# Moving the low-part split of the following section's fourth weight unit from GpSimd to the Vector engine, and its high-part split earlier on the Scalar engine

A Trainium2 kernel in raw Bass, reviewed for correctness before it was run.

## The reference

~~~python
import math
import jax, jax.numpy as jnp
from jax import lax
import numpy as np
D_MODEL = 1024
BATCH = 1
SEQ = 256
DEPTH = 4
N_MIXERS = 3
N_META = 16
BLOCK_Q = 128
RMS_EPS = 1e-6
SB_HEADS = 8
SB_HEAD_DIM = D_MODEL // SB_HEADS
SB_SCALE = 1.0 / math.sqrt(SB_HEAD_DIM)
MLA_HEADS = 8
MLA_NOPE_DIM = 128
MLA_ROPE_DIM = 64
MLA_V_DIM = 128
MLA_Q_RANK = 3 * D_MODEL // 8
MLA_KV_RANK = D_MODEL // 4
MLA_SCALE = 1.0 / math.sqrt(MLA_NOPE_DIM + MLA_ROPE_DIM)
ROPE_THETA = 10000.0
RW_HEAD_DIM = 64
RW_HEADS = D_MODEL // RW_HEAD_DIM
RW_DECAY_LORA = 64
RW_A_LORA = 64
RW_GATE_LORA = 160
RW_LN_EPS = 64e-5
D_FF = ((8 * D_MODEL // 3 + 127) // 128) * 128
N_SB = (DEPTH + 2) // 3
N_MLA = (DEPTH + 1) // 3
N_RWKV = DEPTH // 3
kernel_name = 'hybrid_sb_mla_rwkv7_macaron'
def _rmsnorm(x, g):
    xf = x.astype(jnp.float32)
    y = xf * lax.rsqrt(jnp.mean(xf * xf, axis=-1, keepdims=True) + RMS_EPS)
    return (y * g.astype(jnp.float32)).astype(x.dtype)
def _swiglu(h, w_in, w_out):
    gate, up = jnp.split(h @ w_in, 2, axis=-1)
    return (jax.nn.silu(gate) * up) @ w_out
def _query_blocks(length):
    blocks = [(0, N_META)]
    for q0 in range(N_META, length, BLOCK_Q):
        blocks.append((q0, min(BLOCK_Q, length - q0)))
    return blocks
def _block_sweep(q, k, v, block_fn):
    outs = []
    for q0, tq in _query_blocks(q.shape[2]):
        tk = q0 + tq
        outs.append(block_fn(q[:, :, q0:q0 + tq], k[:, :, :tk], v[:, :, :tk], q0))
    return jnp.concatenate(outs, axis=2)
def _stick_breaking_block(qb, kp, vp, q0):
    tq, tk = qb.shape[2], kp.shape[2]
    nkb = -(-tk // BLOCK_Q)
    pad = nkb * BLOCK_Q - tk
    kp = jnp.pad(kp, ((0, 0), (0, 0), (0, pad), (0, 0)))
    vp = jnp.pad(vp, ((0, 0), (0, 0), (0, pad), (0, 0)))
    z = jnp.einsum('bhqd,bhkd->bhqk', qb, kp).astype(jnp.float32)
    valid = jnp.arange(nkb * BLOCK_Q)[None, :] < (q0 + jnp.arange(tq))[:, None]
    log_1m = jnp.where(valid, -jax.nn.softplus(z), 0.0)
    lb = log_1m.reshape(log_1m.shape[0], log_1m.shape[1], tq, nkb, BLOCK_Q)
    idx = jnp.arange(BLOCK_Q)
    incl = (idx[:, None] >= idx[None, :]).astype(jnp.float32)
    within = jnp.einsum('bhqnk,kj->bhqnj', lb, incl)
    bidx = jnp.arange(nkb)
    later = (bidx[:, None] > bidx[None, :]).astype(jnp.float32)
    carry = jnp.einsum('bhqn,nm->bhqm', within[..., 0], later)
    r = (within + carry[..., None]).reshape(z.shape)
    a = jnp.where(valid, jnp.exp(z + r), 0.0)
    return jnp.einsum('bhqk,bhkd->bhqd', a.astype(vp.dtype), vp)
def _softmax_block(qb, kp, vp, q0):
    tq, tk = qb.shape[2], kp.shape[2]
    z = jnp.einsum('bhqd,bhkd->bhqk', qb, kp).astype(jnp.float32) * MLA_SCALE
    valid = jnp.arange(tk)[None, :] <= (q0 + jnp.arange(tq))[:, None]
    p = jax.nn.softmax(jnp.where(valid, z, -jnp.inf), axis=-1)
    return jnp.einsum('bhqk,bhkd->bhqd', p.astype(vp.dtype), vp)
def _stick_breaking_mixer(h, w_in, w_out):
    b, l, _ = h.shape
    qkv = (h @ w_in).reshape(b, l, 3, SB_HEADS, SB_HEAD_DIM)
    qkv = jnp.transpose(qkv, (2, 0, 3, 1, 4))
    q = qkv[0] * jnp.asarray(SB_SCALE, qkv.dtype)
    o = _block_sweep(q, qkv[1], qkv[2], _stick_breaking_block)
    return jnp.transpose(o, (0, 2, 1, 3)).reshape(b, l, SB_HEADS * SB_HEAD_DIM) @ w_out
def _rope(t, pos):
    half = t.shape[-1] // 2
    inv_freq = ROPE_THETA ** (-jnp.arange(half, dtype=jnp.float32) / half)
    ang = pos.astype(jnp.float32)[:, None] * inv_freq[None, :]
    cos = jnp.cos(ang)[None, :, None, :]
    sin = jnp.sin(ang)[None, :, None, :]
    tf = t.astype(jnp.float32)
    t1, t2 = tf[..., :half], tf[..., half:]
    return jnp.concatenate([t1 * cos - t2 * sin, t1 * sin + t2 * cos], axis=-1).astype(t.dtype)
def _mla_mixer(h, w_in, q_norm, kv_norm, w_uq, w_ukv, w_out):
    b, l, _ = h.shape
    c = h @ w_in
    c_q = c[..., :MLA_Q_RANK]
    c_kv = c[..., MLA_Q_RANK:MLA_Q_RANK + MLA_KV_RANK]
    k_rope = c[..., MLA_Q_RANK + MLA_KV_RANK:]
    pos = jnp.arange(l)
    q = (_rmsnorm(c_q, q_norm) @ w_uq).reshape(b, l, MLA_HEADS, MLA_NOPE_DIM + MLA_ROPE_DIM)
    kv = (_rmsnorm(c_kv, kv_norm) @ w_ukv).reshape(b, l, MLA_HEADS, MLA_NOPE_DIM + MLA_V_DIM)
    q = jnp.concatenate([q[..., :MLA_NOPE_DIM], _rope(q[..., MLA_NOPE_DIM:], pos)], axis=-1)
    k_rope = jnp.broadcast_to(_rope(k_rope[:, :, None, :], pos), (b, l, MLA_HEADS, MLA_ROPE_DIM))
    k = jnp.concatenate([kv[..., :MLA_NOPE_DIM], k_rope], axis=-1)
    v = kv[..., MLA_NOPE_DIM:]
    o = _block_sweep(jnp.transpose(q, (0, 2, 1, 3)), jnp.transpose(k, (0, 2, 1, 3)),
                     jnp.transpose(v, (0, 2, 1, 3)), _softmax_block)
    return jnp.transpose(o, (0, 2, 1, 3)).reshape(b, l, MLA_HEADS * MLA_V_DIM) @ w_out
def _rwkv7_scan(r, w, k, v, a, bb):
    nb, _, nh, n = r.shape
    def step(s, inp):
        r_t, w_t, k_t, v_t, a_t, b_t = inp
        sa = jnp.einsum('bhij,bhj->bhi', s, a_t)
        s = s * w_t[:, :, None, :] + sa[..., None] * b_t[:, :, None, :] + v_t[..., None] * k_t[:, :, None, :]
        return s, jnp.einsum('bhij,bhj->bhi', s, r_t)
    xs = tuple(jnp.swapaxes(t, 0, 1) for t in (r, w, k, v, a, bb))
    s0 = jnp.zeros((nb, nh, n, n), jnp.float32)
    _, y = lax.scan(step, s0, xs)
    return jnp.swapaxes(y, 0, 1)
def _rwkv7_mixer(h, mix, w_in, w0, w1, w2, a0, a1, a2, g1, g2, k_k, k_a, r_k, ln_w, ln_b, w_out):
    b, l, d = h.shape
    f32 = jnp.float32
    heads = lambda t: t.reshape(b, l, RW_HEADS, RW_HEAD_DIM)
    xx = jnp.pad(h, ((0, 0), (1, 0), (0, 0)))[:, :-1] - h
    xs = h[None] + xx[None] * mix[:, None, None, :]
    rkv = jnp.einsum('nbld,nde->nble', xs[:3], w_in)
    r, k, v = rkv[0].astype(f32), rkv[1].astype(f32), rkv[2].astype(f32)
    xw, xa, xg = xs[3], xs[4], xs[5]
    w_log = -jax.nn.softplus(-(w0 + jnp.tanh(xw @ w1) @ w2).astype(f32)) - 0.5
    decay = jnp.exp(-jnp.exp(w_log))
    a = jax.nn.sigmoid((a0 + (xa @ a1) @ a2).astype(f32))
    g = (jax.nn.sigmoid(xg @ g1) @ g2).astype(f32)
    kk = heads(k * k_k.astype(f32))
    kk = kk / jnp.maximum(jnp.linalg.norm(kk, axis=-1, keepdims=True), 1e-12)
    k = k * (1.0 + (a - 1.0) * k_a.astype(f32))
    y = _rwkv7_scan(heads(r), heads(decay), heads(k), heads(v), -kk, kk * heads(a))
    mu = jnp.mean(y, axis=-1, keepdims=True)
    var = jnp.mean(jnp.square(y - mu), axis=-1, keepdims=True)
    y = ((y - mu) * lax.rsqrt(var + RW_LN_EPS)).reshape(b, l, d) * ln_w.astype(f32) + ln_b.astype(f32)
    bonus = jnp.sum(heads(r) * heads(k) * r_k.astype(f32), axis=-1, keepdims=True) * heads(v)
    y = (y + bonus.reshape(b, l, d)) * g
    return y.astype(h.dtype) @ w_out
def setup_inputs(seed: int = 0) -> dict:
    key = jax.random.key(seed)
    counter = [0]
    def nxt():
        counter[0] += 1
        return jax.random.fold_in(key, counter[0])
    def nrm(shape, scale):
        return jax.random.normal(nxt(), shape, jnp.float32) * scale
    def gain(shape):
        return 1.0 + nrm(shape, 0.05)
    d = D_MODEL
    mla_in_w = MLA_Q_RANK + MLA_KV_RANK + MLA_ROPE_DIM
    return {
        'x': nrm((BATCH, SEQ, d), 1.0),
        'meta_tokens': nrm((N_META, d), 1.0),
        'norm_gains': gain((DEPTH, 3, 2, d)),
        'ffn_w_in': nrm((DEPTH, 2, d, 2 * D_FF), d ** -0.5),
        'ffn_w_out': nrm((DEPTH, 2, D_FF, d), D_FF ** -0.5),
        'sb_w_in': nrm((N_SB, d, 3 * SB_HEADS * SB_HEAD_DIM), d ** -0.5),
        'sb_w_out': nrm((N_SB, SB_HEADS * SB_HEAD_DIM, d), (SB_HEADS * SB_HEAD_DIM) ** -0.5),
        'mla_w_in': nrm((N_MLA, d, mla_in_w), d ** -0.5),
        'mla_q_norm': gain((N_MLA, MLA_Q_RANK)),
        'mla_kv_norm': gain((N_MLA, MLA_KV_RANK)),
        'mla_w_uq': nrm((N_MLA, MLA_Q_RANK, MLA_HEADS * (MLA_NOPE_DIM + MLA_ROPE_DIM)), MLA_Q_RANK ** -0.5),
        'mla_w_ukv': nrm((N_MLA, MLA_KV_RANK, MLA_HEADS * (MLA_NOPE_DIM + MLA_V_DIM)), MLA_KV_RANK ** -0.5),
        'mla_w_out': nrm((N_MLA, MLA_HEADS * MLA_V_DIM, d), (MLA_HEADS * MLA_V_DIM) ** -0.5),
        'rw_mix': jax.random.uniform(nxt(), (N_RWKV, 6, d), jnp.float32),
        'rw_w_in': nrm((N_RWKV, 3, d, d), d ** -0.5),
        'rw_w0': jax.random.uniform(nxt(), (N_RWKV, d), jnp.float32, -6.0, -1.0),
        'rw_w1': nrm((N_RWKV, d, RW_DECAY_LORA), d ** -0.5),
        'rw_w2': nrm((N_RWKV, RW_DECAY_LORA, d), 0.3 * RW_DECAY_LORA ** -0.5),
        'rw_a0': nrm((N_RWKV, d), 0.1),
        'rw_a1': nrm((N_RWKV, d, RW_A_LORA), d ** -0.5),
        'rw_a2': nrm((N_RWKV, RW_A_LORA, d), 0.3 * RW_A_LORA ** -0.5),
        'rw_g1': nrm((N_RWKV, d, RW_GATE_LORA), d ** -0.5),
        'rw_g2': nrm((N_RWKV, RW_GATE_LORA, d), RW_GATE_LORA ** -0.5),
        'rw_k_k': 0.85 + nrm((N_RWKV, d), 0.05),
        'rw_k_a': gain((N_RWKV, d)),
        'rw_r_k': nrm((N_RWKV, RW_HEADS, RW_HEAD_DIM), 0.1),
        'rw_ln_w': gain((N_RWKV, d)),
        'rw_ln_b': nrm((N_RWKV, d), 0.01),
        'rw_w_out': nrm((N_RWKV, d, d), d ** -0.5),
    }
def reference(x, meta_tokens, norm_gains, ffn_w_in, ffn_w_out, sb_w_in, sb_w_out,
              mla_w_in, mla_q_norm, mla_kv_norm, mla_w_uq, mla_w_ukv, mla_w_out,
              rw_mix, rw_w_in, rw_w0, rw_w1, rw_w2, rw_a0, rw_a1, rw_a2, rw_g1, rw_g2,
              rw_k_k, rw_k_a, rw_r_k, rw_ln_w, rw_ln_b, rw_w_out):
    b = x.shape[0]
    meta = jnp.broadcast_to(meta_tokens.astype(x.dtype)[None], (b, N_META, D_MODEL))
    h = jnp.concatenate([meta, x], axis=1)
    for i in range(DEPTH):
        g = norm_gains[i]
        h = h + 0.5 * _rmsnorm(_swiglu(_rmsnorm(h, g[0, 0]), ffn_w_in[i, 0], ffn_w_out[i, 0]), g[0, 1])
        u = _rmsnorm(h, g[1, 0])
        kind, slot = i % N_MIXERS, i // N_MIXERS
        if kind == 0:
            m = _stick_breaking_mixer(u, sb_w_in[slot], sb_w_out[slot])
        elif kind == 1:
            m = _mla_mixer(u, mla_w_in[slot], mla_q_norm[slot], mla_kv_norm[slot],
                           mla_w_uq[slot], mla_w_ukv[slot], mla_w_out[slot])
        else:
            m = _rwkv7_mixer(u, rw_mix[slot], rw_w_in[slot], rw_w0[slot], rw_w1[slot], rw_w2[slot],
                             rw_a0[slot], rw_a1[slot], rw_a2[slot], rw_g1[slot], rw_g2[slot],
                             rw_k_k[slot], rw_k_a[slot], rw_r_k[slot], rw_ln_w[slot], rw_ln_b[slot],
                             rw_w_out[slot])
        h = h + _rmsnorm(m, g[1, 1])
        h = h + 0.5 * _rmsnorm(_swiglu(_rmsnorm(h, g[2, 0]), ffn_w_in[i, 1], ffn_w_out[i, 1]), g[2, 1])
    return h[:, N_META:]
_drawn_inputs = setup_inputs
def setup_inputs(seed=0):
    import zlib
    import numpy as np
    out = dict(_drawn_inputs(seed))
    spreads = {}
    factors = {'rw_w1': 4.462, 'rw_w2': 4.647, 'rw_a0': 2.753, 'rw_ln_b': 8.0}
    for name, (base, spread) in spreads.items():
        noise = np.random.default_rng([zlib.crc32(name.encode()), seed]).standard_normal(out[name].shape)
        drawn = base * np.exp(spread * noise) if base else spread * noise
        out[name] = __import__('jax').numpy.asarray(drawn.astype(out[name].dtype))
    for name, factor in factors.items():
        out[name] = (out[name] * factor).astype(out[name].dtype)
    return out
~~~

## The kernel before

This version passed the check below.

Parts that the change does not touch are left out, as marked.

~~~python
from contextlib import ExitStack
import numpy as np
import concourse.bass as bass
from concourse import mybir
from concourse.alu_op_type import AluOpType as ALU
ACT = mybir.ActivationFunctionType
AX = mybir.AxisListType
F32, F32R, BF16 = mybir.dt.float32, mybir.dt.float32r, mybir.dt.bfloat16
P = 128
D = 1024
DT_ = D // P
META, SEQ = 16, 256
L = META + SEQ
DEPTH = 4
FF = 2816
FT = FF // P
HALF = FT // 2
NH = 8
RING = 4
CAP = 11
EPS = 1e-6
LN_EPS = 64e-5
V_MIX, V_W0, V_KK, V_KA, V_RK, V_LNW, V_LNB = 5, 53, 69, 77, 85, 93, 101
LAG = 3
SUM_AFTER = 6
FILL = 10
NCH, LEVELS = 5, 6
PAIRS = 4
NEG = -1e30
TC = 64
LP = 320
TAIL = L - P
T0, T1, T2 = slice(0, 272), slice(272, 416), slice(416, 432)
CAUSAL = 432
SB_SCALE = 1.0 / float(np.sqrt(np.float64(128)))
MLA_SCALE = 1.0 / float(np.sqrt(np.float64(192)))
class Section:
    def __init__(self, name, start, units, blocks, array, first):
        self.name, self.start, self.units, self.blocks, self.array, self.first = name, start, units, blocks, array, first
        self.iters = units // RING
# ... lines 41 to 70 left out
def build(nc, A, out, layers):
    secs = sections(plan_of(layers))
    ctx = ExitStack()
    with ctx:
        sb = lambda name, shape, dt=F32: ctx.enter_context(nc.sbuf_tensor(name, shape, dt))
        sem = lambda name: ctx.enter_context(nc.semaphore(name))
# ... lines 77 to 84 left out
        NC = A["consts"].shape[1]
# ... lines 86 to 96 left out
        bank = [ctx.enter_context(nc.psum_tensor(f"bank{b}", [P, 512], F32)) for b in range(8)]
        xplace = ctx.enter_context(ExitStack())
        w_hi, w_lo = (xplace.enter_context(nc.sbuf_tensor(n, [P, RING, CAP * P], F32R)) for n in ("w_hi", "w_lo"))
        x_hi, x_lo = (xplace.enter_context(nc.sbuf_tensor(n, [P, DT_, L], F32R)) for n in ("x_hi", "x_lo"))
        with ExitStack() as place:
            ps = lambda name, shape, dt=F32: place.enter_context(nc.sbuf_tensor(name, shape, dt))
            hid_hi, hid_lo = ps("hid_hi", [P, FT, L], F32R), ps("hid_lo", [P, FT, L], F32R)
            gs, up, sg, hid = (ps(n, [P, 2, L]) for n in ("gs", "up", "sg", "hid"))
        with ExitStack() as place:
            ps = lambda name, shape, dt=F32: place.enter_context(nc.sbuf_tensor(name, shape, dt))
# ... lines 107 to 109 left out
        with ExitStack() as place:
            ps = lambda name, shape, dt=F32: place.enter_context(nc.sbuf_tensor(name, shape, dt))
# ... lines 112 to 123 left out
        with ExitStack() as place:
            ps = lambda name, shape, dt=F32: place.enter_context(nc.sbuf_tensor(name, shape, dt))
# ... lines 126 to 128 left out
        with ExitStack() as place:
            ps = lambda name, shape, dt=F32: place.enter_context(nc.sbuf_tensor(name, shape, dt))
            xx, lt = ps("xx", [P, DT_, L]), ps("lt", [P, 4, L])
            lr_hi, lr_lo = ps("lr_hi", [P, 4, L], F32R), ps("lr_lo", [P, 4, L], F32R)
        with ExitStack() as place:
            ps = lambda name, shape, dt=F32: place.enter_context(nc.sbuf_tensor(name, shape, dt))
            cs, ex, ex2, ex3 = (ps(n, [P, DT_, L]) for n in ("cs", "ex", "ex2", "ex3"))
        xplace.close()
        with ExitStack() as place:
            ps = lambda name, shape, dt=F32: place.enter_context(nc.sbuf_tensor(name, shape, dt))
# ... lines 139 to 143 left out
        tinv, inv, akv, sa, states = a_, k_, v_, am, a_
        edge = lambda s, k: raw[:, s, DT_ * P + TC * k:DT_ * P + TC * k + TC]
        m_lower, m_upper, m_upper_eq = (edge(0, k) for k in range(3))
        m_level = [edge((3 + k) // 6, (3 + k) % 6) for k in range(LEVELS)]
        ident64, centre64 = edge(1, 3), edge(1, 4)
        pick = lambda k: raw[:, 1, DT_ * P + 5 * TC + 8 * (k % 4):DT_ * P + 5 * TC + 8 * (k % 4) + 8]
        spread = lambda k: raw[0:8, 2 + k % 4 // 2, DT_ * P + P * (k % 2):DT_ * P + P * (k % 2) + P]
        bones, restart = consts[:, C0:C0 + P], consts[:, C0 + P:C0 + P + L]
        per_chunk = lambda mk, count: mk.unsqueeze(1).broadcast_to([P, count, TC])
# ... lines 153 to 158 left out
        raw_arrived = [sem(f"raw_arrived{s}") for s in range(RING)]
        hi_ready, lo_ready = sem("hi_ready"), sem("lo_ready")
        unit_used = sem("unit_used")
        bank_free = [sem(f"bank_free{b}") for b in range(8)]
# ... lines 163 to 170 left out
        z_ready, zraw_ready, zneg_ready, zexp_ready, zln_ready = sem("z_ready"), sem("zraw_ready"), sem("zneg_ready"), sem("zexp_ready"), sem("zln_ready")
        zsp_ready, r_ready = sem("zsp_ready"), sem("r_ready")
        o_ready, ohi_ready = sem("o_ready"), sem("ohi_ready")
        vt_done = sem("vt_done")
        rot_ready = sem("rot_ready")
        zq_ready, ntop_ready, exp_ready, p_ready, pT_done = (sem(n) for n in ("zq_ready", "ntop_ready", "exp_ready", "p_ready", "pT_done"))
        xx_ready, xm_ready, lt_ready, lhi_ready = sem("xx_ready"), sem("xm_ready"), sem("lt_ready"), sem("lhi_ready")
        rwc_loaded, kprime_ready = sem("rwc_loaded"), sem("kprime_ready")
        kksq_ready, kkmax_ready, kklog_ready, kkroot_ready, head_sum = (sem(n) for n in ("kksq_ready", "kkmax_ready", "kklog_ready", "kkroot_ready", "head_sum"))
        csprev_ready, pprev_ready, pinv_ready, pinc_ready = (sem(n) for n in ("csprev_ready", "pprev_ready", "pinv_ready", "pinc_ready"))
        bonus_ready, ops_ready = sem("bonus_ready"), sem("ops_ready")
        tok_done, gram_done, akv_done, y_done, z_done = (sem(n) for n in ("tok_done", "gram_done", "akv_done", "y_done", "z_done"))
        level0_made, tinv0_ready, inv0_ready, aml_ready, tinv_ready = (sem(n) for n in ("level0_made", "tinv0_ready", "inv0_ready", "aml_ready", "tinv_ready"))
        u_done, sa_done, s_done, out_done = (sem(n) for n in ("u_done", "sa_done", "s_done", "out_done"))
        ysq_ready, var_done, yrs_ready, yrs_spread = (sem(n) for n in ("ysq_ready", "var_done", "yrs_ready", "yrs_spread"))
        scaled_gate_ready, offset_made, offset_ready, yg_ready = (sem(n) for n in ("scaled_gate_ready", "offset_made", "offset_ready", "yg_ready"))
        dve_chain = sem("dve_chain")
        stored = sem("stored")
        block = ctx.enter_context(nc.Block())
        def rounds(eng, sec, body, ahead, peel=False):
            if peel:
                body(0, lambda s: ahead(sec, 1, s))
            if sec.iters > 1 + peel:
                with eng.Fori(1 if peel else 0, sec.iters - 1) as i:
                    body(i, lambda s: ahead(sec, i + 1, s))
            after = following[sec.name_key]
            body(sec.iters - 1, lambda s: ahead(after, 0, s) if after else None)
        def fourth_unit_late(sec):
            after = following[sec.name_key]
            return after is not None and after.name != "mla_in"
        z_banks = (4, 5, 0, 1)
        following = {s.name_key: t for s, t in zip(secs, secs[1:] + [None])}
        def gain(layer, sub, post, j):
            c = ((layer * 3 + sub) * 2 + post) * DT_ + j
            return gains[:, c:c + 1]
        last_cut = lambda layer: META if layer == layers[-1] and layer % 3 == 0 else 0
        uses_at = {}
        @block.tensor
        def _(pe):
            uses = [0] * 8
            n = dict(x=0, hid=0, sq=0, head=0, mhead=0, vt=0, hsum=0, gained=0, kept=0, cut=0)
            take = iter(secs)
            cols = lambda: slice(n["cut"], L)
            def claim(b):
                pe.wait_ge(bank_free[b], uses[b] + 1)
                uses[b] += 1
            def taken(*banks):
                for b in banks:
                    pe.wait_ge(bank_free[b], uses[b] + 1)
            def product(sec, block_of, ready, only=None, each_tile=False, first=None):
                if not only:
                    uses_at[sec.name_key] = list(uses)
                firsts = {}
                for s in range(RING):
                    for j in range(sec.blocks):
                        b, k, (xh, xl), start, stop = block_of(s, j)
                        if start:
                            firsts[b] = firsts.get(b, 0) + 1
                def body(i, ahead):
                    seen = {}
                    for s in range(RING):
                        pe.wait_ge(lo_ready, sec.start + RING * i + s + 1)
                        for j in range(sec.blocks):
                            b, k, (xh, xl), start, stop = block_of(s, j)
                            if start:
                                pe.wait_ge(bank_free[b], uses[b] + firsts[b] * i + seen.get(b, 0) + 1)
                                seen[b] = seen.get(b, 0) + 1
                            ready(s, k)
                            o, wh, wl = bank[b][:, cols()], w_hi[:, s, P * j:P * j + P], w_lo[:, s, P * j:P * j + P]
                            nc.tensor.matmul(o, wh, xh[:, k, cols()], start=start, stop=False)
                            nc.tensor.matmul(o, wh, xl[:, k, cols()], start=False, stop=False)
                            last = nc.tensor.matmul(o, wl, xh[:, k, cols()], start=False, stop=stop)
                            if each_tile and stop and j + 1 < sec.blocks:
                                last.then_inc(tile_done, 1)
                        last.then_inc(unit_used, 1)
                if only is not None:
                    base = list(uses)
                    for b, c in firsts.items():
                        uses[b] = base[b] - c * only
                    body(only, None)
                    for b, c in firsts.items():
                        uses[b] = base[b] + c
                    return
                if first:
                    first(sec)
                rounds_plain(pe, sec, body, 1 if first else 0)
                for b, c in firsts.items():
                    uses[b] += c * sec.iters
            def rounds_plain(eng, sec, body, start=0):
                if sec.iters > 1 + start:
                    with eng.Fori(start, sec.iters) as i:
                        body(i, None)
                else:
                    body(start, None)
            x_parts, hid_parts = (x_hi, x_lo), (hid_hi, hid_lo)
            def x_ready_first(count=DT_, last_slot=0):
                base = n["x"]
                n["x"] += count
                return lambda s, k: pe.wait_ge(x_ready, base + k + 1) if s <= last_slot else None
            def input_sum(cut=None):
                n["hsum"] += 1
                if cut is None:
                    cut = n["cut"]
                if n["hsum"] == 1:
# ... lines 275 to 277 left out
            def first_round(sec, behind_norm=True, sum_cut=None):
                base = n["x"]
                n["x"] += DT_
                early, c = DT_ // 2 if behind_norm else 0, cols()
                w_parts = lambda s, k: (bank[s][:, c], w_hi[:, s, P * k:P * k + P], w_lo[:, s, P * k:P * k + P])
                def unit_begins(s):
                    pe.wait_ge(lo_ready, sec.start + s + 1)
                    pe.wait_ge(bank_free[s], uses[s] + 1)
                def block_of_unit(s, k):
# ... lines 287 to 296 left out
                for k in range(DT_):
# ... lines 298 to 302 left out
                    for s in (0, 1):
                        o, wh, wl = w_parts(s, k)
                        nc.tensor.matmul(o, wh, x_hi[:, k, c], start=(k == 0), stop=False)
                        nc.tensor.matmul(o, wl, x_hi[:, k, c], start=False, stop=False)
                    if early and k % 2:
                        block_of_unit(2, k // 2)
                    if behind_norm:
# ... lines 310 to 324 left out
            def sum_squares(count, b):
                for k in range(count):
# ... lines 327 to 329 left out
                    n["sq"] += 1
            def sum_output(after):
                n["sq"] += DT_
                pe.wait_ge(sq_free, 1 + n["sq"] - n["kept"])
# ... lines 334 to 526 left out
            def item(key, p, done, name, left, right, total=NCH):
                X = 2 * (counts["item"] % 4)
# ... lines 529 to 644 left out
            def head_outputs_and_projection(sec):
# ... lines 646 to 690 left out
                def first(sec):
                    for s in range(RING):
                        pe.wait_ge(lo_ready, sec.start + s + 1)
                        pe.wait_ge(bank_free[s], uses[s] + 1)
                    for k in range(DT_):
# ... lines 696 to 698 left out
                        for s in range(RING):
                            o, wh, wl = bank[s][:, 0:L], w_hi[:, s, P * k:P * k + P], w_lo[:, s, P * k:P * k + P]
                            nc.tensor.matmul(o, wh, x_hi[:, k, :], start=k == 0, stop=False)
                            nc.tensor.matmul(o, wh, x_lo[:, k, :], start=False, stop=False)
# ... lines 703 to 713 left out
        def _(sp):
# ... lines 715 to 720 left out
            def load(sec, i, s, first=False):
                u = sec.start + RING * i + s
                if not first:
                    sp.wait_ge(lo_ready, u - RING + 1)
                sp.dma_start(raw[:, s, 0:sec.blocks * P],
                             A[sec.array][sec.first + RING * i + s, :, :]).then_inc(raw_arrived[s], 16)
            for s in range(RING):
# ... lines 728 to 730 left out
            for sec in secs:
                start = 1 if sec.start == 0 else 0
                if sec.iters - start > 1:
                    with sp.Fori(start, sec.iters) as i:
                        for s in range(RING):
                            load(sec, i, s)
                elif sec.iters > start:
                    for s in range(RING):
                        load(sec, start, s)
                if sec.name == "lora1":
                    sp.wait_ge(unit_used, sec.start)
                    sp.dma_start(consts[:, C0:C0 + P + L], A["rwc"]).then_inc(rwc_loaded, 16)
                    sp.dma_start(raw[:, :, DT_ * P:CAP * P], A["masks"]).then_inc(rwc_loaded, 16)
            sp.wait_ge(h_ready, DT_ * 3 * len(layers))
            sp.dma_start(out, h[:, :, META:L]).then_inc(stored, 16)
            sp.wait_ge(stored, 16)
        @block.scalar
        def _(act):
            n = dict(sq=0, sg=0, norm=0, xf=0, h=0, hid=0, head=0, mhead=0, vt=0, hsum=0, log=0, kept=0, cut=0)
            cols = lambda: slice(n["cut"], L)
            take = iter(secs)
            def split_hi(sec, i, s, first=False):
                u = sec.start + RING * i + s
                act.wait_ge(raw_arrived[s], 16 * (sec.start // RING + i + 1))
                if not first:
                    act.wait_ge(unit_used, u - RING + 1)
                nc.scalar.activation(w_hi[:, s, 0:sec.blocks * P], raw[:, s, 0:sec.blocks * P],
                                     ACT.Copy).then_inc(hi_ready, 1)
            def square(src, k, at):
                act.wait_ge(sq_free, at + 1 - n["kept"])
# ... lines 761 to 773 left out
            def finish_norm(count, width, squares, k0=0, b=5, parts=True):
                act.wait_ge(sq_free, 2 + squares - n["kept"])
                inverse_root(rstd, b, width)
                if not parts:
                    n["xf"] += count
                    return
                for k in range(k0, k0 + count):
                    n["xf"] += 1
                    act.wait_ge(xf_ready, n["xf"])
                    nc.scalar.activation(x_hi[:, k, :], m[:, k, :], ACT.Copy).then_inc(xhi_ready, 1)
            def residual_norm_in():
                n["h"] += DT_
                norm_in([h[:, k, :] for k in range(DT_)], D, lambda k: act.wait_ge(h_ready, n["h"] - DT_ + k + 1), False)
            def gained(layer, sub, first=False):
                for k in range(DT_):
                    if not first:
                        n["h"] += 1
                        act.wait_ge(h_ready, n["h"])
                    nc.scalar.activation(x_hi[:, k, cols()], h[:, k, cols()], ACT.Copy, scale=gain(layer, sub, 0, k)).then_inc(hg_hi_ready, 1)
                    if not first:
                        nc.scalar.activation(m[:, k, cols()], h[:, k, cols()], ACT.Square).then_inc(hsq_ready, 1)
                if first:
                    split_hi(secs[0], 0, 2, first=True)
                    split_hi(secs[0], 0, 3, first=True)
                    nc.scalar.activation(m[:, :, cols()], h[:, :, cols()], ACT.Square).then_inc(hsq_ready, DT_)
            def input_root():
                n["hsum"] += 1
                act.wait_ge(hsum_done, n["hsum"])
                inverse_root(xr, 5, D)
            def norm_out(sec, half):
                n["norm"] += 1
                act.wait_ge(sum_done, n["norm"])
                n["kept"] += 1
                inverse_root(bank[4], 4, D, half)
                if fourth_unit_late(sec):
                    split_hi(following[sec.name_key], 0, 3)
            def squares_of(sec):
                two = sec.units == 2 * DT_
                per, base = (2, n["sq"]) if two else (4, n["sq"])
                def body(i, ahead):
                    for t in range(per):
                        if two:
                            ahead(2 * t)
                        last = 2 * t + 1 if two else t
                        act.wait_ge(unit_used, sec.start + RING * i + last + 1)
                        square(bank[2 * t if two else t][:, cols()], base + t, base + per * i + t)
                        if not (fourth_unit_late(sec) and last == 3 and isinstance(i, int) and i == sec.iters - 1):
                            ahead(last)
                rounds(act, sec, body, split_hi)
                n["sq"] += DT_
            def swiglu():
                sec_in, sec_out = next(take), next(take)
                base, at_start = n["sg"], uses_at[sec_in.name_key]
                def body(i, ahead):
                    first = isinstance(i, int) and i == 0
                    if first:
                        ahead(0)
                        ahead(1)
                        input_root()
                        nc.scalar.preload_act_table(ACT.Silu)
                    for f in range(2):
                        act.wait_ge(bank_free[2 * f], at_start[2 * f] + i + 2)
                        act.wait_ge(hid_ready, base + 2 * i + f + 1)
                        nc.scalar.activation(sg[:, f, cols()], gs[:, f, cols()], ACT.Silu).then_inc(sg_ready, 1)
                        if f or not first:
                            ahead(2 * f)
                            ahead(2 * f + 1)
                rounds(act, sec_in, body, split_hi, peel=True)
                n["sg"] += FT
                nc.scalar.preload_act_table_set("natural_log_exp_and_others")
                squares_of(sec_out)
                norm_out(sec_out, True)
            def take_o(count):
                act.wait_ge(o_ready, n["head"] + 1)
                nc.scalar.activation(x_hi[:, n["head"] % NH, :], bank[count][:, 0:L], ACT.Copy).then_inc(ohi_ready, 1)
# ... lines 849 to 854 left out
            def stick_breaking(cut):
                sec_q, sec_kv, sec_out = next(take), next(take), next(take)
                def body(i, ahead):
                    for s in range(RING):
                        if s == 2 and isinstance(i, int) and i == 0:
                            input_root()
                        ahead(s)
                rounds(act, sec_q, body, split_hi, peel=True)
                rounds(act, sec_kv, lambda i, ahead: [ahead(s) for s in range(RING)], split_hi)
                take_values(vt)
                base = n["mhead"]
# ... lines 866 to 889 left out
            def take_tiles(sec, per_unit, dst, every=2):
                def body(i, ahead):
                    for s in range(RING):
# ... lines 893 to 896 left out
                        ahead(s)
                rounds(act, sec, body, split_hi)
            def latent_attention(cut):
                s_in, s_uq, s_ukv, sec_out = (next(take) for _ in range(4))
                for i, (sec, at) in enumerate(((s_in, 1), (s_uq, 0))):
                    split_hi(sec, at, 0)
                    if i == 0:
                        split_hi(sec, at, 1)
                        input_root()
                    for t in range(3):
                        if i or t:
                            split_hi(sec, at, t + 1)
                        g = 3 * i + t
                        if g < 5:
# ... lines 911 to 941 left out
            def time_mixing(cut):
# ... lines 943 to 993 left out
                for sec, dst, following_mix in ((sec_k, k_, r_), (sec_r, r_, v_), (sec_v, v_, None)):
                    if sec is sec_k:
                        nc.scalar.preload_act_table_set("natural_log_exp_and_others")
                    def body(i, ahead):
                        for s in range(RING):
                            if i == 1 and s == 3 and following_mix is not None:
                                parts_of_mix(following_mix, sec.start + sec.units)
                            act.wait_ge(unit_used, sec.start + RING * i + s + 1)
                            nc.scalar.activation(dst[:, RING * i + s, 0:L], bank[s][:, 0:L], ACT.Copy).then_inc(bank_free[s], 1)
                            ahead(s)
                            if (sec.name, i, s) in between:
                                between[sec.name, i, s]()
                    rounds(act, sec, body, lambda of, i, s: split_hi(of, i, s) if of is not sec_out else None, peel=True)
                def evacuate(key, p, done, dst, total=NCH):
                    X, _, _, base = core_at[key, p]
# ... lines 1009 to 1025 left out
                for c in range(NCH):
                    if c:
                        split_hi(sec_out, 0, c - 1)
                    for H in range(2):
                        for odd in range(2):
# ... lines 1031 to 1058 left out
            for at, layer in enumerate(layers):
                if at == 0:
                    act.wait_ge(loaded, 32)
                    split_hi(secs[0], 0, 0, first=True)
                    split_hi(secs[0], 0, 1, first=True)
                gained(layer, 0, at == 0)
                swiglu()
                if layer % 3 == 2:
                    residual_norm_in()
                else:
                    gained(layer, 1)
                (stick_breaking, latent_attention, time_mixing)[layer % 3](last_cut(layer))
                gained(layer, 2)
                swiglu()
        @block.gpsimd
        def _(pool):
            n = dict(apply=0, xhi=0, cut=0)
            take = iter(secs)
            def split_lo(sec, i, s, first=False):
                u = sec.start + RING * i + s
                pool.wait_ge(hi_ready, u + 1)
                w = slice(0, sec.blocks * P)
                nc.gpsimd.tensor_tensor(w_lo[:, s, w], raw[:, s, w], w_hi[:, s, w], ALU.subtract).then_inc(lo_ready, 1)
            def split_section():
                def body(i, ahead):
                    for s in range(RING):
                        ahead(s)
                rounds(pool, next(take), body, split_lo)
            def output_section():
                sec = next(take)
                def body(i, ahead):
                    for s in range(RING):
                        if not (fourth_unit_late(sec) and s == 3 and isinstance(i, int) and i == sec.iters - 1):
                            ahead(s)
                rounds(pool, sec, body, split_lo)
                add_residual(sec)
            def add_residual(sec):
                for k in range(1, DT_):
                    n["apply"] += 1
                    pool.wait_ge(apply_ready, n["apply"])
                    c = slice(n["cut"], L)
                    nc.gpsimd.tensor_tensor(h[:, k, c], h[:, k, c], m[:, k, c], ALU.add).then_inc(h_ready, 1)
                if fourth_unit_late(sec):
                    split_lo(following[sec.name_key], 0, 3)
            def low_parts(count, k0=0):
                for k in range(k0, k0 + count):
                    n["xhi"] += 1
                    pool.wait_ge(xhi_ready, n["xhi"])
                    nc.gpsimd.tensor_tensor(x_lo[:, k, :], m[:, k, :], x_hi[:, k, :], ALU.subtract).then_inc(x_ready, 1)
            def low_parts_of(src, ring=DT_):
                for k in range(DT_):
                    n["xhi"] += 1
                    pool.wait_ge(xhi_ready, n["xhi"])
                    nc.gpsimd.tensor_tensor(x_lo[:, k, :], src[:, k % ring, 0:L], x_hi[:, k, :], ALU.subtract).then_inc(x_ready, 1)
            def time_mixing():
                for src in (w_, a_, g_):
                    low_parts_of(src)
                def body(i, ahead):
                    for s in range(RING):
                        pool.wait_ge(lhi_ready, s + 1)
                        nc.gpsimd.tensor_tensor(lr_lo[:, s, :], lt[:, s, :], lr_hi[:, s, :], ALU.subtract).then_inc(bank_free[s], 1)
                        if s < 2:
                            ahead(s)
                    ahead(2)
                    ahead(3)
                rounds(pool, next(take), body, split_lo)
                def body(i, ahead):
                    for s in range(RING):
                        if s == 2:
                            low_parts_of(k_)
                        ahead(s)
                rounds(pool, next(take), body, split_lo)
                for following_mix in (r_, v_, None):
                    def body(i, ahead):
                        for s in range(RING):
                            if i == 1 and s == 3 and following_mix is not None:
                                low_parts_of(following_mix)
                            ahead(s)
                    rounds(pool, next(take), body, lambda of, i, s: split_lo(of, i, s) if of.array != "rw_out" else None, peel=True)
                vec = lambda c: vecs[:, c:c + 1]
                def level_part(lv, p):
# ... lines 1140 to 1172 left out
                for s in range(RING):
                    split_lo(sec_out, 0, s)
                low_parts(DT_)
                for s in range(RING):
                    split_lo(sec_out, 1, s)
                for s in range(3):
                    split_lo(following[sec_out.name_key], 0, s)
                add_residual(sec_out)
            for s in range(RING):
                split_lo(secs[0], 0, s, first=True)
            for at, layer in enumerate(layers):
                split_section()
# ... lines 1185 to 1202 left out
        def _(dve):
            steps = Steps(dve, dve_chain)
            n = dict(sq=0, sg=0, std=0, head=0, mhead=0, vt=0, xf=0, x=0, gained=0, hsq=0, kept=0, cut=0)
            cols = lambda: slice(n["cut"], L)
            take = iter(secs)
            def inverse_root():
                n["std"] += 1
                dve.wait_ge(rstd_ready, n["std"])
            def low_part(layer, sub, k):
# ... lines 1212 to 1214 left out
                nc.vector.scalar_tensor_tensor(x_lo[:, k, cols()], h[:, k, cols()], gain(layer, sub, 0, k), x_hi[:, k, cols()], ALU.mult,
                                               ALU.subtract).then_inc(x_ready, 1)
            def input_norm():
                n["hsq"] += DT_
# ... lines 1219 to 1225 left out
                    last = nc.vector.scalar_tensor_tensor(dst, bank[b][:, cols()], ins_scale, xr[:, cols()], ALU.mult, ALU.mult)
                else:
                    last = nc.vector.tensor_tensor(dst, bank[b][:, cols()], xr[:, cols()], ALU.mult)
                last.then_inc(bank_free[b], 1)
            def norm_in(tiles, gain_of, k0=0):
                inverse_root()
                n["xf"] += len(tiles)
                n["x"] += len(tiles)
                for k, src in enumerate(tiles):
                    nc.vector.scalar_tensor_tensor(m[:, k0 + k, :], src, gain_of(k), rstd[:, :], ALU.mult,
                                                   ALU.mult).then_inc(xf_ready, 1)
            def last_product(sec, layer, sub, then=None):
                two = sec.units == 2 * DT_
                per, base = (2 if two else 4), n["sq"]
                steps.link(nc.vector.memset(acc[:, cols()], 0.0))
                def body(i, ahead):
                    for t in range(per):
                        b = 2 * t if two else t
                        dve.wait_ge(sq_ready, base + per * i + t + 1)
                        nc.vector.tensor_copy(m[:, per * i + t, cols()], bank[b][:, cols()]).then_inc(bank_free[b], 1)
                        if isinstance(i, int) and i == sec.iters - 1 and t == per - 1:
                            continue
                        dve.wait_ge(sq_free, base + per * i + t + 2 - n["kept"])
                        nc.vector.tensor_tensor(acc[:, cols()], acc[:, cols()], sq[:, (base + t) % 2, cols()], ALU.add).then_inc(sq_free, 1)
                rounds(dve, sec, body, lambda *a: None)
                n["sq"] += DT_
                n["kept"] += 1
                b = 2 if two else 3
                dve.wait_ge(bank_free[b], uses_at[sec.name_key][b] + sec.iters + 1)
                inverse_root()
                for k in range(DT_):
                    scaled = nc.vector.scalar_tensor_tensor(m[:, k, cols()], m[:, k, cols()], gain(layer, sub, 1, k), bank[4][:, cols()],
                                                            ALU.mult, ALU.mult)
                    if k == 0:
                        steps.link(scaled)
                        nc.vector.tensor_tensor(h[:, 0, cols()], h[:, 0, cols()], m[:, 0, cols()], ALU.add).then_inc(h_ready, 1)
                    else:
                        scaled.then_inc(apply_ready, 1)
                    if then and k >= LAG:
                        low_part(*then, k - LAG)
                if then:
                    for k in range(DT_ - LAG, DT_):
                        low_part(*then, k)
                    input_norm()
            def swiglu(layer, sub, then):
                sec_in, sec_out = next(take), next(take)
                base, at_start = n["sg"], uses_at[sec_in.name_key]
                def body(i, ahead):
                    for f in range(2):
                        k = base + 2 * i + f
                        dve.wait_ge(unit_used, sec_in.start + RING * i + 2 * f + 1)
                        normed(gs[:, f, cols()], 2 * f)
                        dve.wait_ge(unit_used, sec_in.start + RING * i + 2 * f + 2)
                        normed(up[:, f, cols()], 2 * f + 1)
                        dve.wait_ge(bank_free[2 * f + 1], at_start[2 * f + 1] + i + 2)
# ... lines 1281 to 1285 left out
                        nc.vector.tensor_tensor(hid_lo[:, 2 * i + f, cols()], hid[:, f, cols()], hid_hi[:, 2 * i + f, cols()],
                                                ALU.subtract).then_inc(hid_ready, 1)
                rounds(dve, sec_in, body, lambda *a: None)
                n["sg"] += FT
                last_product(sec_out, layer, sub, then)
            def take_o(b):
                dve.wait_ge(ohi_ready, n["head"] + 1)
                hd = n["head"] % NH
                nc.vector.tensor_tensor(x_lo[:, hd, :], bank[b][:, 0:L], x_hi[:, hd, :], ALU.subtract).then_inc(bank_free[b], 1)
                n["head"] += 1
            def take_values(dst):
# ... lines 1297 to 1300 left out
            def stick_breaking(layer):
# ... lines 1302 to 1305 left out
                for sec, at, scale in ((sec_q, 0, SB_SCALE), (sec_kv, 8, None)):
                    n["cut"] = cut if sec is sec_q else 0
                    def body(i, ahead):
                        for s in range(RING):
# ... lines 1310 to 1343 left out
            def latent_attention(layer):
                s_in, s_uq, s_ukv, sec_out = (next(take) for _ in range(4))
                for hd in range(NH):
                    half = slice(64, 128) if hd % 2 == 0 else slice(0, 64)
                    nc.vector.memset(qz[half, hd, :], 0.0)
                for t in range(6):
# ... lines 1350 to 1399 left out
            def time_mixing(layer):
# ... lines 1401 to 1421 left out
                for j in range(DT_):
# ... lines 1423 to 1426 left out
                    nc.vector.tensor_copy(g_[:, j, :], bank[j % 4][:, 0:L]).then_inc(bank_free[j % 4], 1)
                def written(after):
                    for b in range(4):
                        dve.wait_ge(bank_free[b], uses_at[after][b] + 1)
                written(sec_k.name_key)
                dve.wait_ge(xm_ready, n["xm"])
# ... lines 1433 to 1436 left out
                steps.link(last)
                nc.vector.tensor_tensor(ex3[:, :, :], cs[:, :, :], w_[:, :, 0:L], ALU.subtract).then_inc(csprev_ready, 1)
                steps.link(nc.vector.scalar_tensor_tensor(ex2[:, :, :], a_[:, :, 0:L], -1.0, wide(V_KA), ALU.add, ALU.mult))
                for x in (r_, k_, w_, a_, v_):
# ... lines 1441 to 1564 left out
            for at, layer in enumerate(layers):
# ... lines 1566 to 1575 left out
                swiglu(layer, 2, (layers[at + 1], 0) if at + 1 < len(layers) else None)
def units(w, blocks):
    n = w.shape[0] // blocks
    return np.ascontiguousarray(w.reshape(n, blocks, P, P).transpose(0, 2, 1, 3)).reshape(n, P, blocks * P)
# ... lines 1580 to 1658 left out
def kernel(**inputs):
# ... lines 1660 to 1663 left out
    A = {k[3:]: nc.dram_tensor(k, v.shape, F32, kind="ExternalInput").ap() for k, v in given.items()}
    out = nc.dram_tensor("out", (P, DT_, SEQ), F32, kind="ExternalOutput").ap()
# ... lines 1666 to 1670 left out
~~~

## The change

At the end of every output projection, the first four weight units of the next section are split into a high and a low float32r part while the norm and residual run. The old version left the fourth unit, unless `mla_in` followed, until after the norm root on Scalar and after the residual adds on GpSimd. The new version makes its high part straight after the last square and lets the Vector engine make the low part while it would otherwise wait for the sum of squares. GpSimd then goes directly to the residual adds, and the next section finds all four units ready earlier.

~~~diff
--- before.py
+++ after.py
@@ -194,11 +194,10 @@
                 with eng.Fori(1 if peel else 0, sec.iters - 1) as i:
                     body(i, lambda s: ahead(sec, i + 1, s))
             after = following[sec.name_key]
             body(sec.iters - 1, lambda s: ahead(after, 0, s) if after else None)
-        def fourth_unit_late(sec):
-            after = following[sec.name_key]
-            return after is not None and after.name != "mla_in"
+        def fourth_unit_by_vector(sec):
+            return following[sec.name_key] is not None
         z_banks = (4, 5, 0, 1)
         following = {s.name_key: t for s, t in zip(secs, secs[1:] + [None])}
         def gain(layer, sub, post, j):
             c = ((layer * 3 + sub) * 2 + post) * DT_ + j
@@ -804,10 +803,8 @@
                 n["norm"] += 1
                 act.wait_ge(sum_done, n["norm"])
                 n["kept"] += 1
                 inverse_root(bank[4], 4, D, half)
-                if fourth_unit_late(sec):
-                    split_hi(following[sec.name_key], 0, 3)
             def squares_of(sec):
                 two = sec.units == 2 * DT_
                 per, base = (2, n["sq"]) if two else (4, n["sq"])
                 def body(i, ahead):
@@ -816,10 +813,9 @@
                             ahead(2 * t)
                         last = 2 * t + 1 if two else t
                         act.wait_ge(unit_used, sec.start + RING * i + last + 1)
                         square(bank[2 * t if two else t][:, cols()], base + t, base + per * i + t)
-                        if not (fourth_unit_late(sec) and last == 3 and isinstance(i, int) and i == sec.iters - 1):
-                            ahead(last)
+                        ahead(last)
                 rounds(act, sec, body, split_hi)
                 n["sq"] += DT_
             def swiglu():
                 sec_in, sec_out = next(take), next(take)
@@ -1087,9 +1083,9 @@
             def output_section():
                 sec = next(take)
                 def body(i, ahead):
                     for s in range(RING):
-                        if not (fourth_unit_late(sec) and s == 3 and isinstance(i, int) and i == sec.iters - 1):
+                        if not (fourth_unit_by_vector(sec) and s == 3 and isinstance(i, int) and i == sec.iters - 1):
                             ahead(s)
                 rounds(pool, sec, body, split_lo)
                 add_residual(sec)
             def add_residual(sec):
@@ -1097,10 +1093,8 @@
                     n["apply"] += 1
                     pool.wait_ge(apply_ready, n["apply"])
                     c = slice(n["cut"], L)
                     nc.gpsimd.tensor_tensor(h[:, k, c], h[:, k, c], m[:, k, c], ALU.add).then_inc(h_ready, 1)
-                if fourth_unit_late(sec):
-                    split_lo(following[sec.name_key], 0, 3)
             def low_parts(count, k0=0):
                 for k in range(k0, k0 + count):
                     n["xhi"] += 1
                     pool.wait_ge(xhi_ready, n["xhi"])
@@ -1249,8 +1243,13 @@
                         nc.vector.tensor_tensor(acc[:, cols()], acc[:, cols()], sq[:, (base + t) % 2, cols()], ALU.add).then_inc(sq_free, 1)
                 rounds(dve, sec, body, lambda *a: None)
                 n["sq"] += DT_
                 n["kept"] += 1
+                if fourth_unit_by_vector(sec):
+                    after = following[sec.name_key]
+                    w = slice(0, after.blocks * P)
+                    dve.wait_ge(hi_ready, after.start + 4)
+                    nc.vector.tensor_tensor(w_lo[:, 3, w], raw[:, 3, w], w_hi[:, 3, w], ALU.subtract).then_inc(lo_ready, 1)
                 b = 2 if two else 3
                 dve.wait_ge(bank_free[b], uses_at[sec.name_key][b] + sec.iters + 1)
                 inverse_root()
                 for k in range(DT_):
~~~

## The check

The check is the build for the chip, then a run in the instruction-level simulator with its race detector on. The run must end, and the outputs must be finite and agree with the reference within bounds. The ways it can end:

A. it passes
B. a data race: two accesses to the same memory (SBUF, PSUM or DRAM) that nothing orders, a PSUM bank conflict among them
C. a semaphore race: a wait that different increments can meet, or an increment or clear that is not ordered with a wait and can change what the wait sees
D. deadlock or hang: instructions wait on each other for ever, whether the build finds the cycle, the simulator stops, or the run times out
E. NaN or inf turns up in an output or on the way
F. wrong values: finite, but they differ from the reference by more than the check allows
G. a read of memory that was never written or still holds another tile's data, or an access out of bounds
H. the build refuses the kernel: no space, an operand or instruction that the hardware rules do not allow, or a check of the builder such as low-precision accumulation
I. the chip stops the program with an error

## The review, before the run

**Slot 3 buffers: safe.** Vector now writes `w_lo[:, 3, w]` and reads `raw[:, 3, w]` and `w_hi[:, 3, w]` behind `dve.wait_ge(hi_ready, after.start + 4)`. Only Scalar increments `hi_ready`, in unit order, so this value names the unit exactly. Before that increment Scalar waited for `raw_arrived[3]` and for `unit_used` at `u - RING + 1`, which is `after.start`. The DMA has therefore landed and TensorE has finished with the old slot 3.

**Totals: safe.**
- GpSimd skips slot 3 in `output_section`.
- The call in `add_residual` is gone, and the time-mixing path already stops at `range(3)`.
- Vector adds one increment per output section that has a successor, `mla_in` now included.
- Scalar does the high part once, in `squares_of`; the `norm_out` call is removed.
- A wait for all four units, `after.start + 4`, still means all four.

**Deadlock: none found.** Vector's new wait needs Scalar's last square and high copy. Those need `unit_used`, raw data, and `sq_free` counts that Vector has already given. The load of slot 3 needs `lo_ready >= after.start`, which counts only older units.

**Later trips: ordered.** GpSimd's unit `after.start + 4` needs its high part, which needs TensorE to have used unit `after.start`. That use needs inputs from the residual stream, which Vector produces after its own split.

**`lo_ready` within the first four units: the least trusted place.** Until now one engine incremented it in unit order, so `lo_ready >= u + 1` meant "units 0 to u are split". Two readers depend on that. TensorE uses `pe.wait_ge(lo_ready, sec.start + s + 1)` before reading slot `s`. The loader uses `sp.wait_ge(lo_ready, u - RING + 1)` before overwriting `raw[:, s]`.

Numbers for the first layer: the FFN input has 44 units and the FFN output 16, so the next section starts at 60. GpSimd owes increments for units 60, 61 and 62; Vector owes the one for 63. Vector's waits on Scalar are `sq_ready` and `hi_ready >= 64`. Scalar's chain goes back to `unit_used >= 60`, and to a load that waited for `lo_ready >= 60`. Nothing in it waits for GpSimd's splits of 60, 61 or 62, and GpSimd does not wait for Vector there.

The increments are therefore unordered. If GpSimd has finished 60 and 61 and Vector finishes 63, the count is 63. The loader's wait for unit 66, `lo_ready >= 63`, passes and the DMA overwrites `raw[:, 2]` while GpSimd may still be reading it. TensorE's waits for units 60 and 61 can be met early in the same way, and it may read an unfinished `w_lo[:, 0]` or `w_lo[:, 1]`.

Timing does not close this. GpSimd is about half Vector's speed on a two-input elementwise op (Trainium skill, "GPSIMD Engine Reference"). Usually TensorE's time on the last unit gives GpSimd a lead, but no semaphore enforces it. The Trainium skill's "DMA: Bandwidth & Descriptors" describes the same trap for two transfers sharing one semaphore: a later one fills the earlier one's count.

**Contrast in the same kernel.** `h_ready` is also incremented by two engines, Vector for tile 0 and GpSimd for the rest. There GpSimd first waits for `apply_ready`, which Vector raises after its own add, so the order is fixed. `raw_arrived` has one semaphore per slot. The new `lo_ready` increment has neither protection.

**Numerics and operands: safe.** It is the same subtraction on the same tiles, and both inputs start at partition 0. Slices use `after.blocks`, as in `split_lo`.

The detector should object to a `lo_ready` wait that either engine's increment can satisfy. If it follows only the order that happened, a data race on `raw` or `w_lo` is next, or a pass when GpSimd stays ahead.

A 12%, B 13%, C 70%, D 1%, E 0%, F 1%, G 1%, H 2%, I 0%

Forecast: C

## The result

The version failed with a semaphore race.

~~~text
SemaphoreRace: DVE (I-15056) increments semaphore 107:lo_ready from 63 to 64 and is not ordered after SP (I-17769)'s wait for it >= 61, which can be met by Pool (I-13685) (incremented it to 61) and also by this update: on hardware the wait may pass after either.
~~~

## The repair

A later version passed the same check. Against the failing version:

~~~diff
--- before.py
+++ after.py
@@ -1242,18 +1242,19 @@
                         dve.wait_ge(sq_free, base + per * i + t + 2 - n["kept"])
                         nc.vector.tensor_tensor(acc[:, cols()], acc[:, cols()], sq[:, (base + t) % 2, cols()], ALU.add).then_inc(sq_free, 1)
                 rounds(dve, sec, body, lambda *a: None)
                 n["sq"] += DT_
                 n["kept"] += 1
                 if fourth_unit_by_vector(sec):
                     after = following[sec.name_key]
                     w = slice(0, after.blocks * P)
                     dve.wait_ge(hi_ready, after.start + 4)
+                    dve.wait_ge(lo_ready, after.start + 3)
                     nc.vector.tensor_tensor(w_lo[:, 3, w], raw[:, 3, w], w_hi[:, 3, w], ALU.subtract).then_inc(lo_ready, 1)
                 b = 2 if two else 3
                 dve.wait_ge(bank_free[b], uses_at[sec.name_key][b] + sec.iters + 1)
                 inverse_root()
                 for k in range(DT_):
                     scaled = nc.vector.scalar_tensor_tensor(m[:, k, cols()], m[:, k, cols()], gain(layer, sub, 1, k), bank[4][:, cols()],
                                                             ALU.mult, ALU.mult)
                     if k == 0:
                         steps.link(scaled)
~~~

## Why

**The lines.** Before the change, every increment shown of `lo_ready` came from GpSimd's `split_lo`, in unit order. A count of `u + 1` therefore meant that units 0 to `u` were split. The change makes Vector a second incrementer:

`dve.wait_ge(hi_ready, after.start + 4)`
`nc.vector.tensor_tensor(w_lo[:, 3, w], raw[:, 3, w], w_hi[:, 3, w], ALU.subtract).then_inc(lo_ready, 1)`

The `hi_ready` wait shows that Scalar has made the high parts of all four units. It says nothing about GpSimd's low parts of the first three.

**The arithmetic.** The feed-forward input has 44 units (two `f` per trip, `FT` = 22, four units per trip). The output has 16 (`2 * DT_`). The following section then starts at 60. GpSimd should raise the count to 61, 62 and 63 for units 60 to 62, and Vector to 64 for unit 63.

The loader's `sp.wait_ge(lo_ready, u - RING + 1)` is a wait for 61 when `u` is 64. It guards the DMA that overwrites `raw[:, 0]` with unit 64, and it should mean that GpSimd has finished reading unit 60 there.

In the simulated run the order was harmless. Pool raised the count to 61, and Vector came last, from 63 to 64. But nothing made Vector wait for Pool. With GpSimd still at 60, Vector's increment for unit 63 could itself produce 61. The loader could then overwrite `raw[:, 0]` while GpSimd was still subtracting from it. This is the message's "can be met by Pool (I-13685) ... and also by this update".

TensorE is exposed in the same way. `pe.wait_ge(lo_ready, sec.start + s + 1)` could pass for a slot whose `w_lo` is unfinished. The tool named only the loader's wait, and no run shows this second case.

**The repair.** One added line does it:

`dve.wait_ge(lo_ready, after.start + 3)`

In this example Vector now waits for 63, so its increment is always the one to 64. It can no longer supply 61, 62 or 63, and the count names completed units again. The added line is a cure and does not merely quiet the check, because the early increment is now impossible.

It closes no cycle. In `output_section` GpSimd makes the three splits before `add_residual`. The time-mixing path also splits `range(3)` before `add_residual(sec_out)`. Neither waits in between for Vector's `apply_ready`. The passing run agrees.

On the far side, GpSimd's next unit needs its high part. That needs `unit_used` from TensorE, whose inputs come from Vector's later residual work.

**What has nothing to do with it.** The renaming to `fourth_unit_by_vector`, the unconditional `ahead(last)` on Scalar, the call removed from `norm_out`, and the inclusion of sections followed by `mla_in` all remain in the repaired version. Moving the subtraction to Vector was sound in its data: slot 3 is ordered by `hi_ready`. Only the shared count was wrong.

**Not settled.** The run does not show whether GpSimd ever lags enough for the early pass to happen. It also does not show how long Vector stalls at the new wait. A separate semaphore per slot, like `raw_arrived[s]`, should remove the fault too, without that wait (not run).

## On a chip

It could do harm on a chip: the loader could overwrite `raw` during GpSimd's subtraction, or TensorE could read an unfinished `w_lo`, giving wrong weights with nothing to signal it. This rests on the code and on the Trainium skill's "Trainium Architecture — The Big Picture", which says that engines run in parallel and synchronise only through semaphores. It needs GpSimd to lag behind Vector, which the simulated run did not show.

## The review in hindsight

The review named the cause and the right letter. The deciding step was to ask what a value of `lo_ready` meant to its readers: "Until now one engine incremented it in unit order". It then followed Vector's waits back to Scalar and found that "Nothing in it waits for GpSimd's splits of 60, 61 or 62".

Its numbers agree with the message. The section starts at 60 and Vector's increment should be the one to 64. It worked the example at the loader's wait for 63, with GpSimd at 62 completed units. The tool reported the wait for 61, the first threshold of the same group, on the same line of code.

It also set the new increment against `h_ready`, which has two incrementers too. There GpSimd waits on `apply_ready`, so the order is fixed. That contrast pointed at the missing ingredient, and the repair supplies it in one wait. It did not let GpSimd's likely lead in time stand in for an order, and it was right not to: in the simulated run GpSimd was in fact ahead, and the check still failed.

## What to carry to other kernels

When work moves from one engine to another, look at the semaphore it increments as well as the buffers it touches. If waits read that count as "units up to this one are done", a second incrementer must be ordered after every earlier increment and before every later one, or have its own semaphore that the readers of its units wait on. A wait that proves the inputs are ready does not by itself give that order, and a harmless order in one simulated run does not either.
